# A change to a kernel

A Trainium2 kernel in Tile. Each change is traced through the code before it is run; then its result is given, and at the end why.

## The reference

~~~python
import jax, jax.numpy as jnp
from jax import lax
import numpy as np
D_MODEL = 2048
BATCH = 1
SEQ = 256
DEPTH = 1
CHUNK = 64
N_META = 16
D_MIX = D_MODEL
D_POOL = D_MIX // 2
POOL_WINDOWS = (2, 4, 8, 16)
N_POOL_GROUPS = len(POOL_WINDOWS)
POOL_GROUP = D_POOL // N_POOL_GROUPS
D_ATT = D_MIX - D_POOL
HEAD_DIM = 128
N_HEADS = D_ATT // HEAD_DIM
D_IN = D_POOL + 3 * D_ATT + N_HEADS
D_FF = ((8 * D_MODEL // 3 + 255) // 256) * 256
Q_BLOCK = 128
EPS = 1e-6
kernel_name = "hymba_pool_fox_macaron_block"
def rmsnorm(x, g):
    xf = x.astype(jnp.float32)
    y = xf * lax.rsqrt(jnp.mean(xf * xf, axis=-1, keepdims=True) + EPS)
    return (y * g.astype(jnp.float32)).astype(x.dtype)
def swiglu(x, w_gate, w_up, w_down):
    return (jax.nn.silu(x @ w_gate) * (x @ w_up)) @ w_down
def pool_mixer(p, pool_w, pool_scale):
    B, L, _ = p.shape
    pg = p.reshape(B, L, N_POOL_GROUPS, POOL_GROUP)
    c = jnp.cumsum(pg.astype(jnp.float32), axis=1)
    c = jnp.pad(c, ((0, 0), (1, 0), (0, 0), (0, 0)))
    win = jnp.array(POOL_WINDOWS, dtype=jnp.int32)
    end = jnp.arange(1, L + 1, dtype=jnp.int32)[:, None]
    start = jnp.maximum(end - win[None, :], 0)
    gidx = jnp.arange(N_POOL_GROUPS, dtype=jnp.int32)[None, :]
    window_sum = c[:, end, gidx] - c[:, start, gidx]
    count = (end - start).astype(jnp.float32)[None, :, :, None]
    pooled = (window_sum / count - pg.astype(jnp.float32)).astype(p.dtype)
    mixed = jnp.einsum('blgc,gcd->blgd', pooled, pool_w)
    return mixed.reshape(B, L, D_POOL) * pool_scale
def fox_attention(q, k, v, log_f):
    B, L, H, Dh = q.shape
    scale = 1.0 / np.sqrt(Dh).astype(np.float32)
    cum = jnp.cumsum(log_f, axis=-1)
    n_blocks = -(-L // Q_BLOCK)
    Lp = n_blocks * Q_BLOCK
    qp = jnp.pad(q, ((0, 0), (0, Lp - L), (0, 0), (0, 0)))
    cqp = jnp.pad(cum, ((0, 0), (0, 0), (0, Lp - L)))
    qb = qp.reshape(B, n_blocks, Q_BLOCK, H, Dh).transpose(1, 0, 2, 3, 4)
    cqb = cqp.reshape(B, H, n_blocks, Q_BLOCK).transpose(2, 0, 1, 3)
    kpos = jnp.arange(L, dtype=jnp.int32)
    def one_block(args):
        qi, cqi, bi = args
        qpos = bi * Q_BLOCK + jnp.arange(Q_BLOCK, dtype=jnp.int32)
        s = jnp.einsum('bqhd,bkhd->bhqk', qi, k).astype(jnp.float32) * scale
        s = s + (cqi[:, :, :, None] - cum[:, :, None, :])
        s = jnp.where(qpos[:, None] >= kpos[None, :], s, -jnp.inf)
        pr = jax.nn.softmax(s, axis=-1)
        return jnp.einsum('bhqk,bkhd->bqhd', pr.astype(v.dtype), v)
    out = lax.map(one_block, (qb, cqb, jnp.arange(n_blocks, dtype=jnp.int32)))
    out = out.transpose(1, 0, 2, 3, 4).reshape(B, Lp, H * Dh)
    return out[:, :L]
def setup_inputs(seed: int = 0) -> dict:
    key = jax.random.key(seed)
    ks = jax.random.split(key, 20)
    f32 = jnp.float32
    def nrm(k, shape, s):
        return jax.random.normal(k, shape, f32) * s
    def gain(k, shape):
        return 1.0 + 0.05 * jax.random.normal(k, shape, f32)
    return {
        "x": jax.random.normal(ks[0], (BATCH, SEQ, D_MODEL), f32),
        "meta_tokens": nrm(ks[1], (N_META, D_MODEL), 1.0),
        "ffn1_norm": gain(ks[2], (DEPTH, D_MODEL)),
        "ffn1_w_gate": nrm(ks[3], (DEPTH, D_MODEL, D_FF), D_MODEL ** -0.5),
        "ffn1_w_up": nrm(ks[4], (DEPTH, D_MODEL, D_FF), D_MODEL ** -0.5),
        "ffn1_w_down": nrm(ks[5], (DEPTH, D_FF, D_MODEL), D_FF ** -0.5),
        "mix_norm": gain(ks[6], (DEPTH, D_MODEL)),
        "w_in": nrm(ks[7], (DEPTH, D_MODEL, D_IN), D_MODEL ** -0.5),
        "b_forget": jax.random.uniform(ks[8], (DEPTH, N_HEADS), f32, minval=1.0, maxval=5.0),
        "q_norm": gain(ks[9], (DEPTH, HEAD_DIM)),
        "k_norm": gain(ks[10], (DEPTH, HEAD_DIM)),
        "pool_w": nrm(ks[11], (DEPTH, N_POOL_GROUPS, POOL_GROUP, POOL_GROUP), POOL_GROUP ** -0.5),
        "pool_scale": 1.0 + 0.1 * jax.random.normal(ks[12], (DEPTH, D_POOL), f32),
        "w_out": nrm(ks[13], (DEPTH, D_MIX, D_MODEL), D_MIX ** -0.5),
        "ffn2_norm": gain(ks[14], (DEPTH, D_MODEL)),
        "ffn2_w_gate": nrm(ks[15], (DEPTH, D_MODEL, D_FF), D_MODEL ** -0.5),
        "ffn2_w_up": nrm(ks[16], (DEPTH, D_MODEL, D_FF), D_MODEL ** -0.5),
        "ffn2_w_down": nrm(ks[17], (DEPTH, D_FF, D_MODEL), D_FF ** -0.5),
    }
def reference(x, meta_tokens, ffn1_norm, ffn1_w_gate, ffn1_w_up, ffn1_w_down, mix_norm, w_in,
              b_forget, q_norm, k_norm, pool_w, pool_scale, w_out, ffn2_norm, ffn2_w_gate,
              ffn2_w_up, ffn2_w_down):
    B = x.shape[0]
    meta = jnp.broadcast_to(meta_tokens[None].astype(x.dtype), (B, N_META, D_MODEL))
    h = jnp.concatenate([meta, x], axis=1)
    L = h.shape[1]
    for i in range(DEPTH):
        h = h + 0.5 * swiglu(rmsnorm(h, ffn1_norm[i]), ffn1_w_gate[i], ffn1_w_up[i], ffn1_w_down[i])
        u = rmsnorm(h, mix_norm[i])
        z = u @ w_in[i]
        o = D_POOL
        p = z[..., :o]
        q = z[..., o:o + D_ATT].reshape(B, L, N_HEADS, HEAD_DIM)
        k = z[..., o + D_ATT:o + 2 * D_ATT].reshape(B, L, N_HEADS, HEAD_DIM)
        v = z[..., o + 2 * D_ATT:o + 3 * D_ATT].reshape(B, L, N_HEADS, HEAD_DIM)
        f_logit = z[..., o + 3 * D_ATT:]
        pool_out = pool_mixer(p, pool_w[i], pool_scale[i])
        q = rmsnorm(q, q_norm[i])
        k = rmsnorm(k, k_norm[i])
        log_f = jax.nn.log_sigmoid(f_logit.astype(jnp.float32) + b_forget[i].astype(jnp.float32))
        att_out = fox_attention(q, k, v, log_f.transpose(0, 2, 1))
        mix = jnp.concatenate([pool_out, att_out.astype(pool_out.dtype)], axis=-1)
        h = h + mix @ w_out[i]
        h = h + 0.5 * swiglu(rmsnorm(h, ffn2_norm[i]), ffn2_w_gate[i], ffn2_w_up[i], ffn2_w_down[i])
    return h[:, N_META:]
_drawn_inputs = setup_inputs
def setup_inputs(seed=0):
    import zlib
    import numpy as np
    out = dict(_drawn_inputs(seed))
    spreads = {}
    factors = {'q_norm': 6.121, 'k_norm': 6.045, 'ffn2_norm': 3.357}
    for name, (base, spread) in spreads.items():
        noise = np.random.default_rng([zlib.crc32(name.encode()), seed]).standard_normal(out[name].shape)
        drawn = base * np.exp(spread * noise) if base else spread * noise
        out[name] = __import__('jax').numpy.asarray(drawn.astype(out[name].dtype))
    for name, factor in factors.items():
        out[name] = (out[name] * factor).astype(out[name].dtype)
    return out
~~~

## The kernel

This version passes the check below. Parts that the changes do not touch are left out, as marked.

~~~python
from contextlib import ExitStack
import concourse.bass as bass
import concourse.tile as tile
from concourse import mybir
from concourse._compat import with_exitstack
from concourse.masks import make_causal_mask, make_identity
F32 = mybir.dt.float32
F32R = mybir.dt.float32r
BF16 = mybir.dt.bfloat16
AF = mybir.ActivationFunctionType
ALU = mybir.AluOpType
P = 128
D = 2048
ND = D // P
FF = 5632
NF = FF // P
META = 16
SEQ = 256
L = META + SEQ
NH = 8
EPS = 1e-6
HALF = 8
KHALVES = ((0, HALF), (HALF, ND))
THIRDS = ((0, 16), (16, 32), (32, 44))
WINDOWS = (2, 4, 8, 16)
G1, GM, G2, GQ, GK, PSC, BF = 0, 16, 32, 48, 49, 50, 58
NPAR = 64
GLO = 32
@with_exitstack
def hymba_block(ctx: ExitStack, tc: tile.TileContext, t, out: bass.AP):
    nc = tc.nc
    const = ctx.enter_context(tc.tile_pool(name="const", bufs=1))
# ... lines 33 to 47 stand in the diff
    nc.vector.memset(zero, 0.0)
    zero = zero.bitcast(BF16)
    warm = ps_a("warm")
    for _ in range(9):
        nc.tensor.matmul(warm, zero[:, :P], zero[:, :512], start=True, stop=True)
    ones = tmp.tile([P, L], F32, tag="eb", name="one")[:, :P]
    nc.vector.memset(ones, 1.0)
    onesr = const.tile([P, P], F32R, tag="onesr", name="onesr")
    nc.vector.tensor_copy(onesr, ones)
    ident = const.tile([P, P], F32, tag="ident", name="ident")
    make_identity(nc, ident)
    identb = const.tile([P, P], BF16, tag="identb", name="identb")
    make_identity(nc, identb)
# ... lines 61 to 67 stand in the diff
        nc.sync.dma_start(
# ... lines 69 to 75 stand in the diff
            nc.vector.tensor_tensor(out=lo, in0=src, in1=hi.bitcast(F32), op=ALU.subtract)
        else:
            nc.scalar.activation(hi, src, AF.Copy, scale=scale)
            nc.vector.scalar_tensor_tensor(
                out=lo, in0=src, scalar=scale, in1=hi.bitcast(F32), op0=ALU.mult, op1=ALU.subtract
            )
        return x
    class Norm:
        def __init__(self, name, off):
            self.name, self.off, self.n, self.acc = name, off, L - off, None
            self.R = tmp1.tile([P, L], F32, tag="R", name=f"R_{name}")[:, : self.n]
        def add(self, i):
            sq = tmp.tile([P, L], F32, tag="sq", name=f"sq_{self.name}{i}")[:, : self.n]
            if self.acc is None:
                self.acc = tmp1.tile([P, L], F32, tag="acc", name=f"acc_{self.name}")[:, : self.n]
                nc.scalar.activation(self.acc, h[i][:, self.off :], AF.Square)
            else:
                nc.scalar.activation(sq, h[i][:, self.off :], AF.Square)
                nc.vector.tensor_add(self.acc, self.acc, sq)
        def finish(self):
            ps = ps_b(f"ps_{self.name}")[:, : self.n]
            nc.tensor.matmul(ps, onesr.bitcast(F32), self.acc, start=True, stop=True)
            v = tmp1.tile([P, L], F32, tag="nv", name=f"v_{self.name}")[:, : self.n]
            nc.vector.tensor_scalar(v, ps, 1.0 / D, EPS, op0=ALU.mult, op1=ALU.add)
            rsqrt(self.R, v, self.n, self.name)
    def rsqrt(out_, v, n, name):
        y = tmp1.tile([P, 2 * L], F32, tag="ry", name=f"ry_{name}")[:, :n]
        s = tmp1.tile([P, 2 * L], F32, tag="rs", name=f"rs_{name}")[:, :n]
        nc.scalar.activation(y, v, AF.Ln)
        nc.scalar.activation(y, y, AF.Exp, scale=-0.5)
        nc.vector.tensor_mul(s, y, y)
# ... lines 107 to 116 stand in the diff
        if n != SEQ or not apart:
            nc.tensor.matmul(ps[:, :n], wh, x[:, 0, :], start=first, stop=False)
            nc.tensor.matmul(ps[:, :n], wh, x[:, 1, :], start=False, stop=False)
            nc.tensor.matmul(ps[:, :n], wl, x[:, 0, :], start=False, stop=last)
            return
        if last:
            nc.tensor.matmul(ps[:, SEQ:], wl, x[:, 0, :], start=False, stop=False)
        nc.tensor.matmul(
            ps.rearrange("p (a n) -> p a n", a=2), wh, x, start=first, stop=last
        )
        if not last:
            nc.tensor.matmul(ps[:, SEQ:], wl, x[:, 0, :], start=False, stop=False)
    def halves(ps, n, apart):
        return [ps[:, :SEQ], ps[:, SEQ:]] if apart else [ps[:, :n]]
    def total(ps, n, name):
        if n != SEQ:
            return ps[:, :n]
        s = tmp.tile([P, L], F32, tag="pw", name=name)[:, :SEQ]
        nc.vector.tensor_reduce(
# ... lines 136 to 181 stand in the diff
        def gate_up(js, pieces, before):
            pss = {}
            def start():
                for j in js:
                    pss[j, 0], pss[j, 1] = ps_a(f"{name}g{j}"), ps_b(f"{name}u{j}")
            C(start)
            for k0, k1 in pieces:
                C(lambda k0=k0, k1=k1: before(k0, k1))
                for j in js:
                    for w in range(2):
                        def mul(whl, j=j, w=w, k0=k0, k1=k1):
                            for k in range(k0, k1):
                                mm3(pss[j, w], whl, x[k], k - k0, k == 0, k == ND - 1)
                        hf = k0 // HALF
                        W(wgu[j, w, hf, :, k0 - hf * HALF : k1 - hf * HALF, :], k1 - k0, mul)
            def evac():
                for j in js:
                    a = tmp.tile([P, L], F32, tag="ea", name=f"{name}a{j}")[:, :T]
                    b = tmp.tile([P, L], F32, tag="eb", name=f"{name}b{j}")[:, :T]
                    nc.vector.tensor_mul(a, total(pss[j, 0], T, f"{name}ta{j}"), norm.R)
                    nc.scalar.activation(a, a, AF.Silu)
                    nc.vector.tensor_mul(b, total(pss[j, 1], T, f"{name}tb{j}"), norm.R)
                    nc.vector.tensor_mul(b, b, a)
                    g[j] = split(b, T, f"g{j % 16}", name=f"{name}s{j}")
            return evac
        def down(d, third):
            f0, f1 = THIRDS[third]
            pss = {}
            apart = T == SEQ and (third, d) != (len(THIRDS) - 1, ND - 1)
            for s in range(f0, f1, HALF):
                nk = min(HALF, f1 - s)
                def mul(whl, s=s, nk=nk):
                    if s == f0:
                        pss[0] = ps_a(f"{name}d{third}_{d}")
                    for k in range(s, s + nk):
                        mm3(pss[0], whl, g[k], k - s, k == f0, k == f1 - 1, apart)
                W(wd[s // HALF, d, :, :nk, :], nk, mul)
            def evac():
                for part in halves(pss[0], T, apart):
                    nc.vector.scalar_tensor_tensor(
                        out=h[d][:, off:], in0=part, scalar=0.5, in1=h[d][:, off:],
                        op0=ALU.mult, op1=ALU.add,
                    )
                if third == len(THIRDS) - 1:
                    after(d)
            C(evac)
        for third, (f0, f1) in enumerate(THIRDS):
            held = []
            j = f0
            while j < f1:
# ... lines 232 to 238 left out
                if len(held) > 1 or j == 1:
                    C(norm.finish)
                for evac in held:
                    C(evac)
                held = []
            for d in range(ND):
                down(d, third)
    x1 = {}
    norm1 = Norm("n1", 0)
    def prep1(k0, k1):
        for k in range(k0, k1):
            x1[k] = split(h[k], L, f"x{k}", scale=par[:, G1 + k : G1 + k + 1], name=f"x1_{k}")
    def add1(k0, k1):
        for k in range(k0, k1):
            norm1.add(k)
    x2 = {}
    nm = {}
    def after1(d):
        if d == 0:
            nm["mix"] = Norm("nm", 0)
        nm["mix"].add(d)
        x2[d] = split(h[d], L, f"x{d}", scale=par[:, GM + d : GM + d + 1], name=f"x2_{d}")
    ffn("f1", t["wgu1"], t["wd1"], x1, norm1, 0, after1, (prep1, add1))
    cu = {}
    heads = [dict() for _ in range(NH)]
    mix = {}
    def in_tile(j, evac, off=0):
        pss = {}
        for hf in range(2):
            def mul(whl, hf=hf):
                if hf == 0:
                    pss[0] = ps_a(f"z{j}")
                for k in range(HALF):
                    kk = hf * HALF + k
                    mm3(pss[0], whl, x2[kk][:, :, off:], k, kk == 0, kk == ND - 1)
            W(t["win"][j, hf], HALF, mul)
        C(lambda: evac(total(pss[0], L - off, f"zt{j}")))
    def gates_tile(evac):
        pss = {}
        for hf in range(2):
            def mul(whl, hf=hf):
                if hf == 0:
                    pss[0] = ps_a("zf")
                for k in range(HALF):
                    kk = hf * HALF + k
                    for part in range(2):
                        nc.tensor.matmul(
# ... lines 286 to 292 stand in the diff
    p3 = tmp1.tile([P, SEQ], F32R, tag="p3", name="p3")
    def prepare():
        one = tmp.tile([P, L], F32, tag="sq", name="one2")
        nil = tmp.tile([P, L], F32, tag="sq", name="nil")
        nc.gpsimd.memset(one, 1.0)
        nc.gpsimd.memset(nil, 0.0)
        for pl in range(2):
            nc.scalar.copy(cu["k"][:, pl, :], one)
        for x in v3s + [p3]:
# ... lines 302 to 308 stand in the diff
        cu["q"][hd] = q
        for a, n in ((2, 0), (3, 1)):
            nc.gpsimd.dma_start(
                out=q[r + a : r + a + 1, :], in_=cu["c"][n][hd : hd + 1, META:]
            )
    def forget(ps):
        R = nm["mix"].R
        x, e, d, p = (
            tmp.tile([P, L], F32, tag=n, name=f"f_{n}")[:NH, :] for n in ("pz", "pz", "pm", "pm")
        )
        nc.scalar.copy(x, ps[GLO : GLO + NH, :])
        nc.vector.tensor_add(x, ps[:NH, :], x)
        nc.vector.tensor_mul(x, x, R[:NH, :])
        nc.vector.tensor_scalar_add(x, x, par[:NH, BF : BF + 1])
        nc.scalar.activation(e, x, AF.Abs)
        nc.scalar.activation(e, e, AF.Exp, scale=-1.0)
# ... lines 325 to 330 left out
        for c in (15, 13, 11, 9, 7, 5, 3):
            if c == 9:
                yield
            nc.vector.scalar_tensor_tensor(
                out=p, in0=p, scalar=1.0 / c, in1=d, op0=ALU.add, op1=ALU.mult
            )
        nc.vector.scalar_tensor_tensor(out=p, in0=p, scalar=1.0, in1=e, op0=ALU.add, op1=ALU.mult)
        yield
        nc.vector.tensor_scalar_min(x, x, 0.0)
        nc.vector.scalar_tensor_tensor(out=x, in0=p, scalar=-2.0, in1=x, op0=ALU.mult, op1=ALU.add)
        nc.vector.memset(p, 1.0)
        nc.vector.tensor_tensor_scan(
            out=d, data0=p, data1=x, initial=0.0, op0=ALU.mult, op1=ALU.add
        )
        yield
        c = [
            pool.tile([P, L], F32R, tag=tag, name=f"c{n}")[:NH, :]
            for n, (pool, tag) in enumerate(((tmp1, "cq0"), (tmp1, "cq1"), (tmp, "pr"), (tmp, "sq")))
        ]
        nc.scalar.copy(c[0], d)
        nc.vector.tensor_tensor(out=c[1], in0=d, in1=c[0].bitcast(F32), op=ALU.subtract)
        nc.scalar.activation(c[2], d, AF.Copy, scale=-1.0)
        nc.vector.scalar_tensor_tensor(
            out=c[3], in0=d, scalar=-1.0, in1=c[2].bitcast(F32), op0=ALU.mult, op1=ALU.subtract
# ... lines 355 to 360 left out
    def thrice(src, tag, lo, name):
        x = tmp.tile([P, 2, M3], F32R, tag=tag, name=name)[:, : src.shape[1], :]
        hi = [i for i in range(3) if i != lo]
# ... lines 364 to 370 left out
    def evac_kqv(hd, what):
        def f(ps):
            H = heads[hd]
            R = nm["mix"].R
            o = META if what == "q" else 0
            z = tmp.tile([P, L], F32, tag=f"z{what}", name=f"z{what}{hd}")[:, o:]
            nc.vector.tensor_mul(z, ps, R[:, o:])
            H[what] = z
            if what == "v":
                H["vm"] = thrice(z[:, None, :META], "vm", 1, f"vm{hd}")
            else:
                if "sq" not in H:
                    H["sq"] = tmp1.tile([P, 2 * L], F32, tag="nvkq", name=f"sqkq{hd}")
                part = slice(0, L) if what == "k" else slice(L, L + SEQ)
                nc.scalar.activation(H["sq"][:, part], z, AF.Square)
# ... lines 386 to 388 left out
    def st_sq(hd):
        H = heads[hd]
        n = L + SEQ
        sq = H["sq"][:, :n]
        sh, sl = (tmp1.tile([P, 2 * L], F32R, tag=f"sq{w}", name=f"sq{w}{hd}")[:, :n] for w in "hl")
# ... lines 394 to 396 left out
    def st_norm(hd):
        H = heads[hd]
# ... lines 399 to 423 left out
    def st_vt(hd):
        H = heads[hd]
        v = H["v"]
        vm = H["vm"]
        ps = ps_b(f"vt{hd}")
# ... lines 429 to 438 left out
    SW = P + META + L
    def st_qk(hd):
        H = heads[hd]
        ps = ps_b(f"s{hd}")
        for q0, q1, nk, s0 in QB:
# ... lines 444 to 452 left out
        pr = tmp.tile([P, SW], F32, tag="pr", name=f"pr{hd}")
        st = tmp.tile([P, 8], F32, tag="st", name=f"st{hd}")
        for b, (q0, q1, nk, s0) in enumerate(QB):
# ... lines 456 to 460 left out
        for b, (q0, q1, nk, s0) in enumerate(QB):
# ... lines 462 to 467 left out
    def st_pt(hd):
        H = heads[hd]
        pr = H["pr"]
# ... lines 471 to 483 left out
    def st_pv(hd):
        H = heads[hd]
        pt0, pt1 = H["pt"]
        vt0, vt1, v3 = H["vt"]
        ps = ps_b(f"o{hd}")[:, :SEQ]
        nc.tensor.matmul(ps, v3, p3, start=True, stop=False)
# ... lines 490 to 494 left out
    def evac_pool(c):
        def f(ps):
            R = nm["mix"].R
            w = WINDOWS[c // 2]
            off = META - w
            n = L - off
            p0 = tmp.tile([P, L], F32, tag="pz", name=f"pz{c}")[:, :n]
            nc.vector.tensor_mul(p0, ps, R[:, off:])
            s, step = p0, 1
            while step < w:
                s2 = tmp.tile([P, L], F32, tag="pw", name=f"pw{c}_{step}")[:, :n]
                a = 2 * step - 1
                nc.vector.tensor_add(s2[:, a:], s[:, a:], s[:, a - step : n - step])
                s, step = s2, 2 * step
            m = tmp.tile([P, SEQ], F32, tag="pm", name=f"pm{c}")
            nc.vector.scalar_tensor_tensor(
                out=m, in0=s[:, w:], scalar=1.0 / w, in1=p0[:, w:], op0=ALU.mult, op1=ALU.subtract
            )
            pooled[c] = split(m, SEQ, f"pl{c % 4}", name=f"pl{c}")
        return f
    def pool_mix(half):
        def mul(whl):
            for gi in range(2):
                gr = 2 * half + gi
                for dt in range(2):
                    ps = ps_b(f"pmx{gr}_{dt}")
                    for ct in range(2):
                        mm3(ps, whl, pooled[2 * gr + ct], gi * 4 + ct * 2 + dt, ct == 0, ct == 1, apart=False)
                    d = 2 * gr + dt
                    mix[d] = split(ps[:, :SEQ], SEQ, f"g{d}", scale=par[:, PSC + d : PSC + d + 1], name=f"mix{d}")
        return mul
    at = {}
    def later(slot, fn, *a):
        at.setdefault(slot, []).append(lambda: fn(*a))
    for hd in range(NH):
# ... lines 530 to 538 left out
    def gates_evac(ps):
        nm["mix"].finish()
        cu["steps"] = forget(ps)
        next(cu["steps"])
    gates_tile(gates_evac)
    order = []
    for hd in range(NH):
        order += [(16 + hd, evac_kqv(hd, "k")), (8 + hd, evac_kqv(hd, "q")), (24 + hd, evac_kqv(hd, "v"))]
    order += [(c, evac_pool(c)) for c in range(6)]
    tail = [(c, evac_pool(c)) for c in (6, 7)]
    def first_token(j):
        return META - WINDOWS[j // 2] if j < 8 else META if j < 16 else 0
    for n, (j, ev) in enumerate(order):
        in_tile(j, ev, first_token(j))
        if n == 1:
            C(prepare)
        if n < 4:
            C(lambda: next(cu["steps"], None))
        for fn in at.get(n, ()):
            C(fn)
    W(t["pw"][0], HALF, pool_mix(0))
    for j, ev in tail:
        in_tile(j, ev, first_token(j))
    for s in sorted(at):
# ... lines 563 to 570 stand in the diff
                wps[d] = ps_a(f"wo{d}")
            for k in range(HALF):
# ... lines 573 to 588 stand in the diff
    out_half(1, 0)
    out_half(0, 1)
    out_evac(0)
    out_half(1, 1)
    out_evac(1)
    for d in range(2, ND):
# ... lines 595 to 610 stand in the diff
    return w.reshape(k // P // HALF, HALF, P, n // P, P).transpose(3, 0, 2, 1, 4)
def kernel(**inputs):
    import numpy as np
    import concourse.bacc as bacc
    from concourse.bass_utils import run_bass_kernel_spmd
    f = {k: np.asarray(v) for k, v in inputs.items()}
# ... lines 617 to 628 stand in the diff
    arrays["win"] = _tiles(win)
    arrays["wout"] = _tiles(f["w_out"][0])[:, ::-1]
    pw = f["pool_w"][0].reshape(2, 2, 2, P, 2, P)
    arrays["pw"] = pw.transpose(0, 3, 1, 2, 4, 5).reshape(2, P, HALF, P)
    par = np.zeros((P, NPAR), np.float32)
    for c, n in ((G1, "ffn1_norm"), (GM, "mix_norm"), (G2, "ffn2_norm")):
        par[:, c : c + ND] = f[n][0].reshape(ND, P).T
    par[:, GQ] = f["q_norm"][0]
    par[:, GK] = f["k_norm"][0]
    par[:, PSC : PSC + 8] = f["pool_scale"][0].reshape(8, P).T
    par[:NH, BF] = f["b_forget"][0]
    arrays["par"] = par
    nc = bacc.Bacc("TRN2", target_bir_lowering=False, num_devices=1)
    ins, t = {}, {}
    for n, a in arrays.items():
# ... lines 644 to 652 stand in the diff
~~~

## The check

Each version is built for the chip and then run in the instruction-level simulator with its race detector on. The run must end, and the outputs must be finite and agree with the reference within bounds. A version can fail by a data race, a semaphore race, a deadlock, NaN or inf, wrong values, a read of memory that it has not written, or a refusal by the build. The simulator fills memory that was never written with NaN and refuses most reads of bytes that still belong to an earlier tile. Tile gives a tile its slot at its first write; tiles of one tag take their slots in the order in which the code first writes them, while other ready work may be reordered; a deadlock over slots is found when the kernel is built.

## Change 1, to the kernel above

~~~diff
--- before.py
+++ after.py
@@ -33,15 +33,25 @@
     rawp = ctx.enter_context(tc.tile_pool(name="rawp", bufs=6))
     hip = ctx.enter_context(tc.tile_pool(name="hip", bufs=4))
     lop = ctx.enter_context(tc.tile_pool(name="lop", bufs=4))
-    actp = ctx.enter_context(tc.tile_pool(name="actp", bufs=1))
-    tmp = ctx.enter_context(tc.tile_pool(name="tmp", bufs=2))
-    tmp1 = ctx.enter_context(tc.tile_pool(name="tmp1", bufs=1))
-    psa = ctx.enter_context(tc.tile_pool(name="psa", bufs=4, space=bass.MemoryType.PSUM))
-    psb = ctx.enter_context(tc.tile_pool(name="psb", bufs=4, space=bass.MemoryType.PSUM))
+    hsp = ctx.enter_context(tc.tile_pool(name="hsp", bufs=1, side="right"))
+    first_x, first_g, first_t = (ctx.enter_context(ExitStack()) for _ in range(3))
+    xp = first_x.enter_context(tc.tile_pool(name="xp", bufs=1, side="right"))
+    gp = first_g.enter_context(tc.tile_pool(name="gp", bufs=1))
+    tmp = first_t.enter_context(tc.tile_pool(name="tmp", bufs=2))
+    tmp1 = first_t.enter_context(tc.tile_pool(name="tmp1", bufs=1))
+    psa = first_t.enter_context(tc.tile_pool(name="psa", bufs=4, space=bass.MemoryType.PSUM))
+    psb = first_t.enter_context(tc.tile_pool(name="psb", bufs=4, space=bass.MemoryType.PSUM))
+    later_pools = {}
+    def late_pool(key, **kw):
+        later_pools[key] = ctx.enter_context(
+            tc.tile_pool(name=key, reuse_waits="tile", **kw)
+        )
+    def ps_q(name):
+        return later_pools["psq"].tile([P, 512], F32, tag="q", name=name)
     def ps_a(name):
-        return psa.tile([P, 512], F32, tag="a", name=name)
+        return ps_q(name) if "psq" in later_pools else psa.tile([P, 512], F32, tag="a", name=name)
     def ps_b(name):
-        return psb.tile([P, 512], F32, tag="b", name=name)
+        return ps_q(name) if "psq" in later_pools else psb.tile([P, 512], F32, tag="b", name=name)
     par = const.tile([P, NPAR], F32, tag="par", name="par")
     nc.sync.dma_start(out=par, in_=t["par"])
     zero = tmp.tile([P, L], F32, tag="ea", name="zero")
@@ -61,7 +71,7 @@
     maskb = const.tile([P, P], BF16, tag="maskb", name="maskb")
     make_causal_mask(nc, maskb, mask_val=-1e30)
     nc.scalar.preload_act_table_set("natural_log_exp_and_others")
-    hs = [const.tile([P, 4, L], F32, tag=f"h{q}", name=f"h{q}") for q in range(4)]
+    hs = [hsp.tile([P, 4, L], F32, tag=f"h{q}", name=f"h{q}") for q in range(4)]
     h = [hs[k // 4][:, k % 4, :] for k in range(ND)]
     FIRST = ((0, 2), (2, 4), (4, 6), (6, 8), (8, 12), (12, 16))
     def load_h(k0, k1):
@@ -69,7 +79,7 @@
             out=hs[k0 // 4][:, k0 % 4 : k0 % 4 + k1 - k0, :], in_=t["h0"][:, k0:k1, :]
         )
     def split(src, n, tag, scale=None, name=""):
-        x = actp.tile([P, 2, L], F32R, tag=tag, name=name)[:, :, :n]
+        x = (xp if tag[0] == "x" else gp).tile([P, 2, L], F32R, tag=tag, name=name)[:, :, :n]
         hi, lo = x[:, 0, :], x[:, 1, :]
         if scale is None:
             nc.scalar.copy(hi, src)
@@ -107,10 +117,10 @@
         nc.vector.scalar_tensor_tensor(out=s, in0=s, scalar=-0.5, in1=v, op0=ALU.mult, op1=ALU.mult)
         nc.vector.scalar_tensor_tensor(out=out_, in0=s, scalar=1.5, in1=y, op0=ALU.add, op1=ALU.mult)
     items = []
-    def W(src, nk, fn, gates=False):
-        items.append(("w", src, nk, fn, gates))
+    def W(src, nk, fn, split=None, ahead=2):
+        items.append(("w", src, nk, fn, split or split_w, ahead))
     def C(fn):
-        items.append(("c", None, 0, fn, False))
+        items.append(("c", None, 0, fn, None, 0))
     def mm3(ps, whl, x, k, first, last, apart=True):
         wh, wl = whl[0][:, k, :], whl[1][:, k, :]
         n = x.shape[-1]
@@ -136,46 +146,53 @@
             out=s, in_=ps.rearrange("p (a n) -> p n a", a=2), axis=mybir.AxisListType.X, op=ALU.add
         )
         return s
+    def split_w(raw, name):
+        nk = raw.shape[1]
+        hi = hip.tile([P, HALF, P], F32R, tag="hi", name=f"hi{name}")[:, :nk, :]
+        nc.scalar.copy(hi, raw)
+        lo = lop.tile([P, HALF, P], F32R, tag="lo", name=f"lo{name}")[:, :nk, :]
+        nc.vector.tensor_tensor(out=lo, in0=raw, in1=hi.bitcast(F32), op=ALU.subtract)
+        return hi, lo
+    def split_gates(raw, name):
+        hi = hip.tile([P, HALF, P], F32R, tag="hi", name=f"hi{name}")
+        nc.scalar.copy(hi, raw)
+        src, dst = raw[:, :, GLO : GLO + NH], hi[:, :, GLO : GLO + NH]
+        nc.vector.tensor_tensor(out=dst, in0=src, in1=dst.bitcast(F32), op=ALU.subtract)
+        return hi, None
     def run(items):
-        DMA_AHEAD, SPLIT_AHEAD = 5, 2
+        DMA_AHEAD = 5
         ws = [i for i, it in enumerate(items) if it[0] == "w"]
+        loads, count = [], 0
+        for i in ws:
+            count += items[i][1] is not None
+            loads.append(count)
         raws, splits = {}, {}
         st = {"d": 0, "s": 0}
         def do_dma():
             n = st["d"]
-            _, src, nk, _, _ = items[ws[n]]
+            _, src, nk, _, _, _ = items[ws[n]]
             if n % 4 == 0 and n < 4 * len(FIRST):
                 load_h(*FIRST[n // 4])
-            raw = rawp.tile([P, HALF, P], F32, tag="raw", name=f"raw{n}")[:, :nk, :]
-            nc.sync.dma_start(out=raw, in_=src)
-            raws[n] = raw
+            if src is not None:
+                raw = rawp.tile([P, HALF, P], F32, tag="raw", name=f"raw{n}")[:, :nk, :]
+                nc.sync.dma_start(out=raw, in_=src)
+                raws[n] = raw
             st["d"] += 1
         def do_split():
             n = st["s"]
-            _, _, nk, _, gates = items[ws[n]]
-            raw = raws.pop(n)
-            hi = hip.tile([P, HALF, P], F32R, tag="hi", name=f"hi{n}")[:, :nk, :]
-            nc.scalar.copy(hi, raw)
-            if gates:
-                lo = None
-                src, dst = raw[:, :, GLO : GLO + NH], hi[:, :, GLO : GLO + NH]
-                nc.vector.tensor_tensor(out=dst, in0=src, in1=dst.bitcast(F32), op=ALU.subtract)
-            else:
-                lo = lop.tile([P, HALF, P], F32R, tag="lo", name=f"lo{n}")[:, :nk, :]
-                nc.vector.tensor_tensor(out=lo, in0=raw, in1=hi.bitcast(F32), op=ALU.subtract)
-            splits[n] = (hi, lo)
+            splits[n] = items[ws[n]][4](raws.pop(n, None), n)
             st["s"] += 1
         n = 0
-        for kind, _, _, fn, _ in items:
-            while st["d"] < min(n + 1 + DMA_AHEAD, len(ws)):
+        for kind, _, _, fn, _, ahead in items:
+            while st["d"] < len(ws) and loads[st["d"]] - loads[n] <= DMA_AHEAD:
                 do_dma()
             if kind == "c":
                 fn()
                 continue
-            while st["s"] < min(n + 1 + SPLIT_AHEAD, len(ws)):
+            while st["s"] < min(n + 1 + ahead, len(ws)):
                 do_split()
             fn(splits.pop(n))
-            n += 1
+            n = min(n + 1, len(ws) - 1)
     def ffn(name, wgu, wd, x, norm, off, after, first=()):
         T = L - off
         g = {}
@@ -286,7 +303,7 @@
                             pss[0][:, :L], whl[0][:, k, :], x2[kk][:, part, :],
                             start=kk + part == 0, stop=kk == ND - 1 and part == 1,
                         )
-            W(t["win"][32, hf], HALF, mul, gates=True)
+            W(t["win"][32, hf], HALF, mul, split_gates)
         C(lambda: evac(pss[0][:, :L]))
     cu["k"] = tmp1.tile([P, 2, L], F32R, tag="cuk", name="cuk")
     v3s = [tmp1.tile([P, P], F32R, tag=f"v3_{i}", name=f"v3_{i}") for i in range(2)]
@@ -302,7 +319,7 @@
             nc.scalar.copy(x, nil[:, : x.shape[-1]])
     def st_cuq(hd):
         r = 32 * (hd % 4)
-        q = actp.tile([P, 2, L], F32R, tag=f"g{NH + hd}", name=f"cuq{hd}")[:, 0, :SEQ]
+        q = gp.tile([P, 2, L], F32R, tag=f"g{NH + hd}", name=f"cuq{hd}")[:, 0, :SEQ]
         one = onesr.bitcast(F32)[:, :1]
         nc.scalar.activation(q, one.to_broadcast([P, SEQ]), AF.Copy, scale=0.0)
         nc.scalar.copy(q[r : r + 2, :], one[r : r + 2, :].to_broadcast([2, SEQ]))
@@ -563,8 +580,46 @@
         if s >= len(order):
             for fn in at[s]:
                 C(fn)
-    x3 = {}
+    def kinds(n):
+        return ["S" if i in (2, 4, 6) and i < n - 1 else "P" for i in range(n)]
+    def operands(src, kind, base, ext, name):
+        m = 4 if kind == "S" else 2
+        b = base.rearrange("p s (a n) -> p s a n", a=4)
+        nc.scalar.copy(b[:, 0], src)
+        nc.vector.tensor_tensor(out=b[:, 1], in0=src, in1=b[:, 0].bitcast(F32), op=ALU.subtract)
+        s = later_pools["x3p"].tile([P, 4, P], F32, tag="t2", name=f"s{name}")[:, :m, :]
+        if kind == "S":
+            nc.vector.tensor_sub(s[:, :2], src[:, :2], src[:, 1:4:2])
+            nc.vector.tensor_sub(s[:, 2], src[:, 0], s[:, 1])
+            nc.vector.tensor_sub(s[:, 3], src[:, 2], s[:, 2])
+        else:
+            nc.vector.tensor_sub(s, src[:, 0:4:2], src[:, 1:4:2])
+        nc.scalar.copy(ext[:, 0], s)
+        nc.vector.tensor_tensor(out=ext[:, 1], in0=s, in1=ext[:, 0].bitcast(F32), op=ALU.subtract)
+    class Side:
+        def __init__(self, pool, key, n):
+            self.pool, self.key, self.kinds = pool, key, kinds(n)
+            self.base, self.ext = {}, {}
+        def alloc(self, u, name):
+            pool = later_pools[self.pool]
+            m = 4 if self.kinds[u] == "S" else 2
+            self.base[u] = pool.tile([P, 2, 4 * P], F32R, tag=f"{self.key}b{u}", name=f"{name}b{u}")
+            self.ext[u] = pool.tile([P, 2, m, P], F32R, tag=f"{self.key}e{u}", name=f"{name}e{u}")
+        def block(self, u, which):
+            where = {"A11": 0, "A21": 1, "A12": 2, "A22": 3}
+            if which in where:
+                x = self.base[u].rearrange("p s (a n) -> p s a n", a=4)[:, :, where[which]]
+            else:
+                x = self.ext[u][:, :, {"W3": 0, "W1": 1, "W2": 2, "W4": 3, "D1": 0, "D2": 1}[which]]
+            return x[:, 0], x[:, 1]
     wps = {}
+    def swap():
+        first_x.close()
+        first_t.close()
+        late_pool("x3p", bufs=1, side="right")
+        late_pool("psq", bufs=8, space=bass.MemoryType.PSUM)
+    C(swap)
+    side3 = Side("x3p", "x", ND // 2)
     def out_half(d, hf):
         def mul(whl):
             if hf == 0:
@@ -573,16 +628,29 @@
                 src = mix[NH + k] if hf == 0 else mix[k]
                 mm3(wps[d], whl, src, k, hf == 0 and k == 0, hf == 1 and k == HALF - 1)
         W(t["wout"][d, hf], HALF, mul)
+    f2n = {}
     def out_evac(d):
         def f():
+            x3p = later_pools["x3p"]
             for part in halves(wps[d], SEQ, True):
                 nc.vector.tensor_add(h[d][:, META:], part, h[d][:, META:])
             if d == 0:
-                nm["f2"] = Norm("n2", META)
-            nm["f2"].add(d)
-            x3[d] = split(
-                h[d][:, META:], SEQ, f"x{d}", scale=par[:, G2 + d : G2 + d + 1], name=f"x3_{d}"
+                f2n["acc"] = x3p.tile([P, SEQ], F32, tag="acc2", name="acc_n2")
+                nc.scalar.activation(f2n["acc"], h[d][:, META:], AF.Square)
+            else:
+                sq = x3p.tile([P, SEQ], F32, tag="sq2", name=f"sq_n2{d}")
+                nc.scalar.activation(sq, h[d][:, META:], AF.Square)
+                nc.vector.tensor_add(f2n["acc"], f2n["acc"], sq)
+            u = d // 2
+            if d % 2 == 0:
+                f2n["a"] = x3p.tile([P, 4, P], F32, tag="t1", name=f"a3_{u}")
+                side3.alloc(u, "x3")
+            nc.scalar.activation(
+                f2n["a"][:, d % 2 * 2 : d % 2 * 2 + 2, :].rearrange("p a n -> p (a n)"),
+                h[d][:, META:], AF.Copy, scale=par[:, G2 + d : G2 + d + 1],
             )
+            if d % 2 == 1:
+                operands(f2n["a"], side3.kinds[u], side3.base[u], side3.ext[u], f"3_{u}")
         C(f)
     out_half(0, 0)
     W(t["pw"][1], HALF, pool_mix(1))
@@ -595,16 +663,218 @@
         out_half(d, 0)
         out_half(d, 1)
         out_evac(d)
-    class Late:
-        @property
-        def R(self):
-            return nm["f2"].R
-        def finish(self):
-            nm["f2"].finish()
-    def after2(d):
-        eng = nc.gpsimd if d < ND - 2 else nc.sync
-        eng.dma_start(out=out[d], in_=h[d][:, META:])
-    ffn("f2", t["wgu2"], t["wd2"], x3, Late(), META, after2)
+    def swap2():
+        first_g.close()
+        late_pool("f2", bufs=1)
+    C(swap2)
+    NB = 512
+    rt = const.tile([P, 8], F32, tag="rt", name="rt")
+    def finish2():
+        f2 = later_pools["f2"]
+        v, y, s = (f2.tile([P, 2], F32, tag=f"n{i}", name=f"n2_{i}") for i in range(3))
+        for i in range(2):
+            ps = ps_q(f"ps_n2{i}")[:, :2]
+            nc.tensor.matmul(
+                ps, f2n["acc"][:, i * P : (i + 1) * P], onesr.bitcast(F32)[:, :2], start=True, stop=True
+            )
+            nc.vector.tensor_scalar(v[:, i : i + 1], ps[:, :1], 1.0 / D, EPS, op0=ALU.mult, op1=ALU.add)
+        nc.scalar.activation(y, v, AF.Ln)
+        nc.scalar.activation(y, y, AF.Exp, scale=-0.5)
+        nc.vector.tensor_mul(s, y, y)
+        nc.vector.scalar_tensor_tensor(out=s, in0=s, scalar=-0.5, in1=v, op0=ALU.mult, op1=ALU.mult)
+        nc.vector.scalar_tensor_tensor(out=rt[:, :2], in0=s, scalar=1.5, in1=y, op0=ALU.add, op1=ALU.mult)
+        nc.vector.tensor_scalar_mul(rt[:, 2:4], rt[:, :2], 0.5)
+    PLAN = {"P": ((2, "A11", 0, 0), (4, "A21", 0, 0), (5, "A21", 0, 1), (3, "D1", 0, 1),
+                  (2, "A12", 1, 0), (4, "A22", 1, 0), (5, "A22", 1, 1), (3, "D2", 1, 1)),
+            "S": ((1, "A11", 0, 0), (2, "A12", 1, 0), (3, "W4", 1, 1), (5, "W1", 2, 0),
+                  (7, "W3", 2, 1), (6, "W2", 3, 0), (4, "A22", 3, 1))}
+    def halfcols(x):
+        return x.rearrange("p a n -> p (a n)").rearrange("p (m c) -> p m c", m=2)
+    def group(name, side, src, evac, between):
+        Q = {}
+        units = side.kinds
+        seq = [(u, n) for u, kd in enumerate(units) for n in range(len(PLAN[kd]))]
+        ends = {}
+        for u, n in seq:
+            q = PLAN[units[u]][n][0]
+            ends.setdefault(q, [(u, n), None])[1] = (u, n)
+        def product(u, n, hl):
+            q, a, _, m = PLAN[units[u]][n]
+            first, last = (ends[q][i] == (u, n) for i in range(2))
+            if first:
+                Q[q] = ps_q(f"{name}q{q}")
+            ah, al = side.block(u, a)
+            bh, bl = (x[:, m, :] for x in hl)
+            nc.tensor.matmul(Q[q], ah, bh, start=first, stop=False)
+            nc.tensor.matmul(Q[q], ah, bl, start=False, stop=False)
+            nc.tensor.matmul(Q[q], al, bh, start=False, stop=last)
+            if last and q in evac:
+                evac[q](Q)
+        for u, kd in enumerate(units):
+            raw = {}
+            def first_block(r, n, raw=raw):
+                raw[0] = halfcols(r)
+                hi, lo = (
+                    later_pools["f2"].tile([P, 1, NB], F32R, tag=f"b{i}", name=f"{name}b{i}_{n}") for i in range(2)
+                )
+                nc.scalar.copy(hi[:, 0], raw[0][:, 0])
+                nc.vector.tensor_tensor(
+                    out=lo[:, 0], in0=raw[0][:, 0], in1=hi[:, 0].bitcast(F32), op=ALU.subtract
+                )
+                return hi, lo
+            def sums(r, n, raw=raw, i=0):
+                def tile_(k):
+                    return later_pools["f2"].tile([P, HALF, P], F32, tag=f"T{k}", name=f"{name}T{k}_{n}")
+                if i == 0:
+                    raw[1] = halfcols(r)
+                    raw["T0"] = tile_(0)
+                    T = halfcols(raw["T0"])
+                    nc.vector.tensor_add(T[:, 0], raw[0][:, 0], raw[0][:, 1])
+                    nc.vector.tensor_add(T[:, 1], raw[0][:, 1], raw[1][:, 1])
+                    return split_w(r, n)
+                if i == 1:
+                    raw["T1"] = tile_(1)
+                    T = halfcols(raw["T1"])
+                    nc.vector.tensor_add(T[:, 0], halfcols(raw["T0"])[:, 1], raw[0][:, 0])
+                    nc.vector.tensor_add(T[:, 1], T[:, 0], raw[1][:, 0])
+                    return split_w(raw["T0"], n)
+                return split_w(raw["T1"], n)
+            steps = range(2) if kd == "P" else range(4)
+            for st in steps:
+                def mul(whl, u=u, kd=kd, st=st):
+                    hl = [x if x.shape[1] == 1 else halfcols(x) for x in whl]
+                    for n, pr in enumerate(PLAN[kd]):
+                        if pr[2] == st:
+                            product(u, n, hl)
+                split = None
+                if kd == "S":
+                    split = first_block if st == 0 else (
+                        lambda r, n, f=sums, i=st - 1: f(r, n, i=i)
+                    )
+                W(src(u, st) if st < 2 else None, HALF, mul, split, ahead=3)
+            for fn in between.get(u, ()):
+                C(fn)
+    def ht(d, i):
+        return hs[d].rearrange("p a n -> p (a n)")[:, i * NB : (i + 1) * NB]
+    def turn(d):
+        def f():
+            for i in range(2):
+                ps = f2n[d, i] = ps_q(f"turn{d}_{i}")
+                for k in range(4):
+                    nc.tensor.transpose(
+                        ps[:, k * P : (k + 1) * P], hs[d][:, k, META + i * P : META + (i + 1) * P], ident
+                    )
+            for i in range(2):
+                nc.scalar.copy(ht(d, i), f2n[d, i])
+        return f
+    def f2t(shape, tag, name, pool="f2"):
+        return later_pools[pool].tile(shape, F32, tag=tag, name=name)
+    def gate_up_evac(j, store):
+        E = {}
+        def after1(Q):
+            for i in range(2):
+                store[i] = f2t([P, NB], f"a{i}", f"ga{j}_{i}")
+            nc.scalar.copy(store[0], Q[1])
+        def after6(Q):
+            E["u"] = f2t([P, NB], "t1", f"gu{j}", "x3p")
+            E["v"] = f2t([P, NB], "t2", f"gv{j}", "x3p")
+            nc.vector.tensor_sub(E["u"], Q[6], store[0])
+            nc.vector.tensor_sub(E["v"], E["u"], Q[7])
+        def gate(i, a, b, op):
+            nc.vector.tensor_tensor(out=store[i], in0=a, in1=b, op=op)
+            nc.scalar.activation(store[i], store[i], AF.Silu, scale=rt[:, i : i + 1])
+        def up(i, c):
+            nc.vector.scalar_tensor_tensor(
+                out=store[i], in0=c, scalar=rt[:, 2 + i : 3 + i], in1=store[i], op0=ALU.mult, op1=ALU.mult
+            )
+        def after2(Q):
+            gate(0, Q[2], store[0], ALU.add)
+        def after4(Q):
+            gate(1, Q[4], E["v"], ALU.subtract)
+        def after5(Q):
+            nc.vector.tensor_add(E["v"], E["v"], Q[5])
+            nc.vector.tensor_add(E["u"], E["u"], Q[5])
+            up(1, E["v"])
+        def after3(Q):
+            nc.vector.tensor_add(E["u"], E["u"], Q[3])
+            up(0, E["u"])
+        return {1: after1, 6: after6, 2: after2, 4: after4, 5: after5, 3: after3}
+    def down_evac(m, done):
+        E = {}
+        a, b = 2 * m, 2 * m + 1
+        def add(d, i, x, op=ALU.add):
+            nc.vector.tensor_tensor(out=ht(d, i), in0=ht(d, i), in1=x, op=op)
+        def after1(Q):
+            E["u"] = f2t([P, NB], "t2", f"du{m}", "x3p")
+            nc.scalar.copy(E["u"], Q[1])
+            add(a, 0, E["u"])
+        def after6(Q):
+            nc.vector.tensor_sub(E["u"], Q[6], E["u"])
+            add(b, 0, E["u"])
+            nc.vector.tensor_sub(E["u"], E["u"], Q[7])
+            add(a, 1, E["u"], ALU.subtract)
+            add(b, 1, E["u"])
+        def after2(Q):
+            add(a, 0, Q[2])
+            done(a, 0)
+        def after4(Q):
+            add(a, 1, Q[4])
+            done(a, 1)
+        def after5(Q):
+            add(b, 1, Q[5])
+            done(b, 1)
+            add(b, 0, Q[5])
+        def after3(Q):
+            add(b, 0, Q[3])
+            done(b, 0)
+        return {1: after1, 6: after6, 2: after2, 4: after4, 5: after5, 3: after3}
+    def tokens_off(side, u, i, store):
+        def f():
+            ps = ps_q(f"gt{side.key}{u}")
+            for k in range(2):
+                for tk in range(2):
+                    c = (2 * i + k) * P
+                    nc.tensor.transpose(
+                        ps[:, (2 * k + tk) * P : (2 * k + tk + 1) * P], store[tk][:, c : c + P], ident
+                    )
+            side.alloc(u, "g")
+            a = f2t([P, 4, P], "t1", f"ga{u}", "x3p")
+            nc.scalar.copy(a.rearrange("p a n -> p (a n)"), ps)
+            operands(a, side.kinds[u], side.base[u], side.ext[u], f"g{u}")
+        return f
+    def f2_stage():
+        waiting = []
+        first = True
+        j0 = 0
+        for third, nj in enumerate((4, 4, 3)):
+            side = Side("f2", "g", 2 * nj)
+            for j in range(j0, j0 + nj):
+                between = {}
+                if first:
+                    between[0] = [finish2]
+                    first = False
+                if j < 4:
+                    between[1] = [turn(j)]
+                for i, fn in enumerate(waiting):
+                    between.setdefault(2 + i, []).append(fn)
+                store = {}
+                group(
+                    f"f2_{j}", side3, lambda u, k, j=j: t["wgu2"][j, u, k],
+                    gate_up_evac(j, store), between,
+                )
+                waiting = [tokens_off(side, 2 * (j - j0) + i, i, store) for i in range(2)]
+            for m in range(2):
+                between = {2 + i: [fn] for i, fn in enumerate(waiting)}
+                waiting = []
+                def done(d, i, third=third):
+                    if third == 2:
+                        nc.sync.dma_start(out=out[i, :, d * NB : (d + 1) * NB], in_=ht(d, i))
+                group(
+                    f"d2_{third}{m}", side, lambda u, k, m=m, j0=j0: t["wd2"][m, 2 * j0 + u, k],
+                    down_evac(m, done), between,
+                )
+            j0 += nj
+    f2_stage()
     run(items)
 def _tiles(w):
     k, n = w.shape
@@ -617,12 +887,15 @@
     arrays = {}
     h0 = np.concatenate([f["meta_tokens"], f["x"][0]], axis=0)
     arrays["h0"] = h0.T.reshape(ND, P, L).transpose(1, 0, 2)
-    for i, n in ((1, "ffn1"), (2, "ffn2")):
-        gu = [_tiles(f[f"{n}_w_{w}"][0]) for w in ("gate", "up")]
-        arrays[f"wgu{i}"] = np.stack(gu, axis=1)
-        wd = f[f"{n}_w_down"][0]
-        wd = np.concatenate([wd, np.zeros((4 * P, D), wd.dtype)], axis=0)
-        arrays[f"wd{i}"] = wd.reshape(6, HALF, P, ND, P).transpose(0, 3, 2, 1, 4)
+    gu = [_tiles(f[f"ffn1_w_{w}"][0]) for w in ("gate", "up")]
+    arrays["wgu1"] = np.stack(gu, axis=1)
+    wd = f["ffn1_w_down"][0]
+    wd = np.concatenate([wd, np.zeros((4 * P, D), wd.dtype)], axis=0)
+    arrays["wd1"] = wd.reshape(6, HALF, P, ND, P).transpose(0, 3, 2, 1, 4)
+    gu = [f[f"ffn2_w_{w}"][0].reshape(ND // 2, 2, P, FF // 512, 512) for w in ("gate", "up")]
+    arrays["wgu2"] = np.stack(gu, axis=4).transpose(3, 0, 1, 2, 4, 5).reshape(FF // 512, ND // 2, 2, P, HALF, P)
+    wd = f["ffn2_w_down"][0].reshape(NF // 2, 2, P, 2, 1024)
+    arrays["wd2"] = wd.transpose(3, 0, 1, 2, 4).reshape(2, NF // 2, 2, P, HALF, P)
     win = f["w_in"][0]
     wf, z = win[:, -NH:], np.zeros((D, GLO - NH), win.dtype)
     win = np.concatenate([win, z, wf, np.zeros((D, P - GLO - NH), win.dtype)], axis=1)
@@ -644,9 +917,9 @@
         a = np.ascontiguousarray(a)
         ins[f"in_{n}"] = a
         t[n] = nc.dram_tensor(f"in_{n}", a.shape, F32, kind="ExternalInput").ap()
-    out = nc.dram_tensor("out_0", (ND, P, SEQ), F32, kind="ExternalOutput").ap()
+    out = nc.dram_tensor("out_0", (2, P, D), F32, kind="ExternalOutput").ap()
     with tile.TileContext(nc) as tc:
         hymba_block(tc, t, out)
     r = run_bass_kernel_spmd(nc, [ins], core_ids=[0])
     o = r.results[0]["out_0"]
-    return np.ascontiguousarray(o.reshape(D, SEQ).T)[None]
+    return np.ascontiguousarray(o.reshape(SEQ, D))[None]
~~~

### Trace

1. Hunks in order.
- Pools: `actp` becomes `xp` (right) and `gp` (left); `hs` moves to `hsp` (right). `tmp`, `tmp1`, `psa` and `psb` sit on closable stacks. `late_pool` and `ps_q` are added.
- `W`/`C`/`run`: items become 6-tuples with a split function and `ahead`; loads are counted, and `src` may be None.
- After attention: `swap` (pools `x3p`, `psq`), `Side`, `operands`, and a new `out_evac`.
- `swap2` opens `f2`. FFN2 becomes 2x2 block products (`PLAN`, kinds S and P) with tokens on partitions.
- Host: `wgu2` and `wd2` are re-laid; `out` becomes (2,P,D).

2. Pool closing. Right stack: hsp, xp. Left stack: const, rawp, hip, lop, gp, tmp, tmp1. `first_x.close()` takes the right top. `first_t.close()` goes psb, psa, tmp1, tmp, the left top. `first_g.close()` later takes gp, which is then the left top. Both ends are therefore closed last-in first-out.

3. Is a closed pool used later? After `swap`, `out_half` uses `mix` (gp), `wps` (`ps_q`) and hip/lop. `pool_mix(1)` reads `pooled` (gp) and calls `split(..., f"g{d}")` (gp) and `ps_b`, which becomes `ps_q`. `total` (tmp) is not called again. The tail tiles and all `at[s]` stages are queued before `C(swap)`. `swap2` follows the last `out_evac`. Split-ahead from the last `out_half` (ahead 2) reaches only unit 0, kind P, hence `split_w` and not `f2`. Nothing stale is read.

4. Space after `swap2`, in bytes.
- const: 256+512+512+256+256+32 = 1824. raw/hi/lo: 24576+16384+16384 = 57344.
- f2: n 96, b 4096, T 8192, a 4096, gb 8·4096 = 32768, ge 3·4096+5·2048 = 22528; total 71776.
- Right: hsp 4·4352 = 17408; x3p 2048·2+1024·2+32768+22528 = 61440.
- Sum 209792 against about 208 KiB, the usable size the Trainium skill gives after the descriptor scratch. It fits by about 3,000 bytes on the printed tiles. A const tile in the left-out lines would count too; none is printed. Before `swap` the old tiles are only redistributed.

5. `run` and raw slots (6). At item n with load number c, loads up to c+5 are issued, reusing the slot of c-1. Worst case: n is step 1 of an S unit, so c-1 is `raw[0]`, last read by `sums` i=1, the split of step 2. The previous item, with ahead 3, split up to (n-1)+3 = n+2, which includes step 2 (n+1). The readers are already issued. For step 0 of any unit, c-1 belongs to a finished unit. hip/lop: splits n..n+3 make 4 live of 4, and n+3 reuses n-1's slot, whose matmuls are issued. `b0`/`b1` have one slot: the next S unit is 6 items on, so its split comes after the earlier matmul. None items: `raws.pop(n, None)`, and `sums` ignores `r` for i=1,2.

6. Block layout. `f2n["a"]` index is 2k+token block, so 0,1,2,3 = A11,A21,A12,A22, matching `where`. `wgu2[j,u,k]` reshapes (2,512) per row: m=0 gate, m=1 up, which agrees with `halfcols`. `wd2[m,unit,k]` has 1024 columns, halves d=2m and 2m+1.

7. Do the S signs work? W3=A11-A21, W1=A21-A22, W2=A11-A21+A22, W4=A12-W2. T0=(B11+B12, B12+B22); T1=(B11+B12+B22, plus B21).
v = Q6-Q1-Q7 = -A21B11+A22(B11+B12+B22).
C21 = Q4-v = A22B21+A21B11. C22 = v+Q5 = A21B12+A22B22.
u+Q5 = C22+(A11-A21)(B12+B22); adding Q3 = W4·B22 gives A11B12+A12B22. C11 = Q1+Q2. All four are right.
P: Q2, Q4 and Q5 are C11, C21 and C22, while Q3 = D1·B12+D2·B22 = C12-C22; u+Q5+Q3 again gives C12. Signs agree.

8. Evacuation order. Kinds(8) = P P S P S P S P; kinds(6) = P P S P S P. Q1 ends in the last S unit at step 0, Q7 just before Q6 (`(7,...,2,1)` before `(6,...,3,0)`), then Q2, Q4, Q5, Q3 in the final P unit. `after6` reads Q7 after its stop. `down_evac` adds v and u to the correct quadrants, and `done` follows the last add of each.

9. PSUM: 8 slots. First group: Q2,Q4,Q5,Q3, then two for `finish2`, two for `turn` (8), then Q1,Q7,Q6 as those free up; `gt` is the eighth. Each transient is read by one copy or scalar op issued beside it. The next group's Q2 follows an evacuation already issued, so no cycle shows.

10. Single-slot tags. `t1`/`t2`: `gu`/`gv` live from `after6` to `after3`, and `tokens_off` takes them after units 2 and 3 of the next group. `du` starts at the last S unit (6 or 4), after those. `a0` is rewritten in `after1` and `a1` in `after4`, past the `gt` transposes. `gb`/`ge` of a new third are written after the old down groups. Units 6 and 7 (or 4 and 5, with nj=3) are produced after units 2 and 3 of the same down group, hence before `side.block` needs them.

11. `turn`: both token blocks are transposed before either copy overwrites `hs[d]`, and the WAR is on tracked tiles. ht spans 1024 of 1088 columns. Four fp32 transposes share one bank; nothing accumulates there.

12. Operand legality. `Q[6]-store[0]`, then `-Q[7]`: one PSUM input each, heeding the skill's warning that a second PSUM input on VectorE reads as zeros. GpSimd touches no PSUM. Matmul N is 512 fp32, one bank. F32R operands are written by copies or subtractions into F32R tiles. `finish2`: [tokens,2] from `acc` and ones; `rt` is a per-token scalar, and silu(gate·R)·up·0.5R matches the reference.

13. Duplicate names (`gb0` in each third) occur in the passing code as well: `f_pz` is made twice by `forget`, and that builds.

14. Output: ht(d,i) holds tokens i·128.. and features d·512..; `out[i, :, d*NB:...]` and `reshape(SEQ, D)` agree.

15. Weighing: no fault was found. `reuse_waits="tile"` is not explained, so reuse of closed pool bytes is the least visible point, with the margin of about 3,000 bytes next. The riskiest new access is `raw[0]` held across splits; the `ahead=3` in `W(src(u, st) if st < 2 else None, ...)` closes it. Forecast: it should pass.

Verdict before the run: it passes the check (chance of passing: 78 in 100).

### Result

The version passed the check. It also gave the right result on a Trainium2 chip.

## Why change 1 passed

A near version gave wrong values:

~~~text
output 0 (1, 256, 2048): relative error 3.960e-01 (under 2e-2 is asked for); farthest at (0, 145, 1586): -5.840339660644531 for 8.263821601867676
~~~

From that version to this one:

~~~diff
--- before.py
+++ after.py
@@ -854,6 +854,6 @@
                     between[0] = [finish2]
                     first = False
-                elif j <= 4:
-                    between[1] = [turn(j - 1)]
+                if j < 4:
+                    between[1] = [turn(j)]
                 for i, fn in enumerate(waiting):
                     between.setdefault(2 + i, []).append(fn)
~~~

The easiest thing to break is the change of layout of `hs` in place. Until `turn(d)` runs, `hs[d]` holds features on partitions; `ht(d, i)` then treats the same bytes as tokens on partitions, and `down_evac` adds into them through `add`. So each `turn(d)` must come before the first down group that adds into `hs[d]`. In `f2_stage` the first third runs j = 0 to 3, then `d2_00` (d = 0, 1) and `d2_01` (d = 2, 3). `if j < 4:` with `between[1] = [turn(j)]` turns all four in those four groups.

The near version had `elif j <= 4:` and `turn(j - 1)`. Its `turn(3)` fell in group j = 4, after `d2_01` had added token-major sums to the still feature-major `hs[3]`; the turn then transposed the mixture. The block d = 3 is features 1536 to 2047. The message's farthest element, feature 1586, lies in it (offset 50). That the other three blocks stayed right is likely, though the message names one element only.

The deciding rule comes from the code: Tile keeps conflicting accesses to the same tile in program order, so these accesses are ordered and nothing races; only their meaning is wrong, hence wrong values.

The trace in hindsight. No single step decided the forecast: the signs (step 7), evacuation order (8), slots (9, 10) and the space sum (4: 209792 on the printed tiles, of about 208 KiB) all hold. Step 11 examined `turn` only internally, both transposes before either copy, and never asked whether every `turn(d)` precedes the first `down_evac` add into its block; that is the place where the near version broke, so the named riskiest access, `raw[0]`, was not it. The result settles the doubts over `reuse_waits="tile"` and the margin of about 3,000 bytes for this build, and the chip run gave the right result too. Step 4 allowed for const tiles in left-out lines.

To carry over. When a change re-lays a buffer in place and later stages accumulate into the new layout, list by loop index which iteration re-lays each block and which first adds to it, and check the last block especially.
